# A change to a kernel

A Trainium2 kernel in Tile for eight cores. Each change is traced through the code before it is run; then its result is given, and at the end why.

## The inputs

From the reference program:

~~~python
D_MODEL = 1024
BATCH = 1
SEQ = 1024
DEPTH = 1
MEM_LEN = 256
EPS = 1e-6
CONV_WIDTH = 3
A_WIDTH = D_MODEL // 2
HEAD_DIM = 64
ATTN_WIDTH = D_MODEL // 2
N_Q_HEADS = ATTN_WIDTH // HEAD_DIM
N_KV_HEADS = N_Q_HEADS // 4
KV_WIDTH = N_KV_HEADS * HEAD_DIM
WINDOW = 128
BLOCK = 128
ROPE_THETA = 500000.0
ROT_DIM = HEAD_DIM // 4
MEM_HEADS = 4
MEM_HEAD_DIM = D_MODEL // 8
MEM_WIDTH = MEM_HEADS * MEM_HEAD_DIM
N_BRANCHES = 3
IN_SIZES = (A_WIDTH, A_WIDTH, A_WIDTH, A_WIDTH,
            ATTN_WIDTH, KV_WIDTH, KV_WIDTH, ATTN_WIDTH,
            MEM_WIDTH, MEM_WIDTH,
            N_BRANCHES * D_MODEL)
IN_WIDTH = sum(IN_SIZES)
kernel_name = "hybrid_gated_conv_swa_memxattn_block"
_drawn_inputs = setup_float32
def setup_float32(seed: int = 0) -> dict:
    key = jax.random.key(0)
    ks = jax.random.split(key, 14)
    f32 = jnp.float32
    nrm = lambda k, shape, fan_in: jax.random.normal(k, shape, f32) * (fan_in ** -0.5)
    gain = lambda k, shape: 1.0 + 0.05 * jax.random.normal(k, shape, f32)
    return {
        "x": jax.random.normal(ks[0], (BATCH, SEQ, D_MODEL), f32),
        "mem": jax.random.normal(ks[1], (BATCH, MEM_LEN, D_MODEL), f32),
        "g_pre": gain(ks[2], (DEPTH, D_MODEL)),
        "w_in": nrm(ks[3], (DEPTH, D_MODEL, IN_WIDTH), D_MODEL),
        "w_conv": nrm(ks[4], (DEPTH, CONV_WIDTH, A_WIDTH), CONV_WIDTH),
        "attn_sink": 0.5 * jax.random.normal(ks[5], (DEPTH, N_Q_HEADS), f32),
        "g_mem": gain(ks[6], (DEPTH, D_MODEL)),
        "w_mem_kv": nrm(ks[7], (DEPTH, D_MODEL, 2 * MEM_WIDTH), D_MODEL),
        "w_up_a": nrm(ks[8], (DEPTH, A_WIDTH, D_MODEL), A_WIDTH),
        "w_up_b": nrm(ks[9], (DEPTH, ATTN_WIDTH, D_MODEL), ATTN_WIDTH),
        "w_up_m": nrm(ks[10], (DEPTH, MEM_WIDTH, D_MODEL), MEM_WIDTH),
        "w_out": nrm(ks[11], (DEPTH, D_MODEL, D_MODEL), D_MODEL),
        "g_post": gain(ks[12], (DEPTH, D_MODEL)),
    }
def setup_float32(seed=0):
    import zlib
    import numpy as np
    out = dict(_drawn_inputs(seed))
    spreads = {}
    factors = {'attn_sink': 64.0, 'g_mem': 8.0, 'w_up_b': 5.012}
    for name, (base, spread) in spreads.items():
        noise = np.random.default_rng([zlib.crc32(name.encode()), seed]).standard_normal(out[name].shape)
        drawn = base * np.exp(spread * noise) if base else spread * noise
        out[name] = __import__('jax').numpy.asarray(drawn.astype(out[name].dtype))
    for name, factor in factors.items():
        out[name] = (out[name] * factor).astype(out[name].dtype)
    return out
def setup_inputs():
    return {k: jnp.asarray(v).astype(jnp.bfloat16) for k, v in setup_float32(0).items()}
~~~

## The kernel

This version passes the check below.

~~~python
import numpy as np
import ml_dtypes
from contextlib import ExitStack
import concourse.bass as bass
from concourse import mybir
from concourse.libnrt import (
    PhysicalAddress,
    get_dma_mask_from_physical,
    logical_to_physical_core_id,
)
F32 = mybir.dt.float32
BF = mybir.dt.bfloat16
ALU = mybir.AluOpType
ACTF = mybir.ActivationFunctionType
AX = mybir.AxisListType
Pool = mybir.EngineType.Pool
SP = mybir.EngineType.SP
PE = mybir.EngineType.PE
ACT = mybir.EngineType.Activation
DVE = mybir.EngineType.DVE
NW = 4
NWARM = 9
WAVES = [(0, 64), (64, 32), (96, 32)]
NV = len(WAVES)
TWS = sorted({n for _, n in WAVES})
GROUPS = [list(range(8))]
def input_shard_spec():
    tok = ("core_b", "core_a")
    return {
        "x": (None, tok, None),
        "mem": (None, tok, None),
        "w_conv": (None, None, "hbm"),
        "attn_sink": (None, "hbm"),
        "w_up_a": (None, None, "hbm"),
        "w_up_b": (None, None, "hbm"),
        "w_up_m": (None, None, "hbm"),
    }
SEG = dict(ab=0, ac=512, ax=1024, az=1536, q=2048, k=2560, v=2688, bz=2816,
           mq=3328, mz=3840, g0=4352, g1=5376, g2=6400)
def _tables():
    bf = ml_dtypes.bfloat16
    inv = np.power(500000.0, -np.arange(8, dtype=np.float64) * (2.0 / 16))
    ang = np.arange(1024, dtype=np.float64)[None, :] * inv[:, None]
    c = np.ones((64, 1024)); s = np.zeros((64, 1024))
    c[0:8] = np.cos(ang); c[8:16] = np.cos(ang)
    s[0:8] = -np.sin(ang); s[8:16] = np.sin(ang)
    NEG = -1e30
    tab = np.ones((4, 128, 1282))
    i = np.arange(128)[:, None]; j = np.arange(128)[None, :]
    for t in range(4):
        for half in (0, 64):
            tab[t, half:half + 64, 0:256] = c[:, t * 256:t * 256 + 256]
            tab[t, half:half + 64, 256:512] = s[:, t * 256:t * 256 + 256]
        for b in range(2):
            n = t * 2 + b
            m = np.zeros((128, 384))
            m[:, 0:128] = np.where(j >= i, 0.0, NEG) if n > 0 else NEG
            m[:, 256:384] = np.where(j <= i, 0.0, NEG) if n < 7 else NEG
            tab[t, :, 512 + b * 384:512 + b * 384 + 384] = m
    tab[0, :, 1280] = 0.0
    tab[3, :, 1281] = 0.0
    perm = np.zeros((128, 128))
    for b in (0, 64):
        for k in range(8):
            perm[b + k + 8, b + k] = 1.0
            perm[b + k, b + k + 8] = 1.0
    dup = np.zeros((128, 256))
    e = np.eye(64)
    dup[0:64, 0:64] = e; dup[0:64, 64:128] = e
    dup[0:64, 128:192] = perm[0:64, 0:64]; dup[0:64, 192:256] = perm[0:64, 0:64]
    sums = []
    for tw in TWS:
        m = np.zeros((128, 128))
        for i in range(128):
            m[i, i % tw::tw] = 1.0
        sums.append(m)
    consts = np.concatenate([perm, dup, *sums], axis=1).astype(bf)
    return np.eye(128).astype(bf), consts, tab.astype(bf)
def _tg(r):
    return (r // 2) % 2 * 2 + r // 4, r % 2
def _rank(t, g):
    t %= 4
    return t % 2 * 4 + t // 2 * 2 + g
def _phys(arm, r):
    base = arm.logical - arm.logical % 8
    return logical_to_physical_core_id(base + r, arm.node_id_4, trn_type="TRN2")
def _peer(arm, r, want=16, skip=0):
    ph = _phys(arm, r)
    mask = get_dma_mask_from_physical(arm.pa.phys, ph)
    engines = [e for e in range(16) if mask >> e & 1]
    m = sum(1 << e for e in engines[skip:skip + want])
    pa = PhysicalAddress.from_phys(ph)
    return pa, m
def kernel(tc, ins, outs):
    nc = tc.nc
    identT, constT, tabT = _tables()
    ident_d = nc.inline_tensor(identT, name="identd")
    con_d = nc.inline_tensor(constT, name="cond")
    tab_d = nc.inline_tensor(tabT, name="tabd")
    with ExitStack() as st:
        st.enter_context(tc.manual_schedule(engines={PE, ACT, DVE, Pool}))
        _kernel(tc, nc, ins, outs[0], st, ident_d, con_d, tab_d)
def _kernel(tc, nc, ins, out, st, ident_d, con_d, tab_d):
    x, mem = ins["x"], ins["mem"]
    w_in = ins["w_in"][0].rearrange("(k p) c -> p k c", p=128)
    wmkv = ins["w_mem_kv"][0].rearrange("(k p) c -> p k c", p=128)
    cp = st.enter_context(tc.sbuf_pool(name="const", bufs=1))
    wp = st.enter_context(tc.sbuf_pool(name="wts", bufs=1))
    sp = st.enter_context(tc.sbuf_pool(name="work", bufs=2))
    sm = st.enter_context(tc.sbuf_pool(name="small", bufs=6))
    pp = st.enter_context(tc.psum_pool(name="ps", bufs=1))
    def pj(shape=(128, 2, 256), dt=F32):
        return pp.tile(list(shape), dt, tag="pj", name="pj", bufs=3)
    def at(shape=(128, 512), dt=F32):
        return pp.tile(list(shape), dt, tag="at", name="at", bufs=4)
    def ovt(shape=(128, 256)):
        return pp.tile(list(shape), F32, tag="ov", name="ov", bufs=1)
    def w1(name, shape=(128, 2, 256)):
        return sp.tile(list(shape), BF, tag="w1", name=name, bufs=10)
    mm = nc.tensor.matmul
    dma = nc.sync.dma_start
    y_own = cp.tile([128, 6, 256], BF, name="yown")
    y_par = cp.tile([128, 6, 256], BF, name="ypar")
    m_mine = [cp.tile([128, 4, tw], BF, name=f"mmine{w}") for w, (_, tw) in enumerate(WAVES)]
    m_send = [cp.tile([128, 4, tw], BF, name=f"msend{w}") for w, (_, tw) in enumerate(WAVES)]
    m_par = [cp.tile([128, 4, tw], BF, name=f"mpar{w}") for w, (_, tw) in enumerate(WAVES)]
    gath = [[cp.tile([128, 256 // tw if tw < 64 else 4, 8 * tw], BF, name=f"gath{w}{i}") for i in range(tw // 32)]
            for w, (_, tw) in enumerate(WAVES)]
    res = [gt[0][:, 0, :] for gt in gath]
    kv = cp.tile([128, 2, 192], BF, name="kv")
    kvh = cp.tile([128, 2, 192], BF, name="kvh")
    csnd = cp.tile([128, 2, 2], BF, name="csnd")
    crcv = cp.tile([128, 2, 2], BF, name="crcv")
    mk_o = cp.tile([128, 2, 64], BF, name="mko")
    mv_o = cp.tile([64, 256], BF, name="mvo")
    mkT = cp.tile([128, 4, 2, 64], BF, name="mkT")
    mV = cp.tile([128, 2, 256], BF, name="mV")
    shared = [kvh, crcv, mkT, mV, y_par, *m_par, *sum(gath, [])]
    cc = st.enter_context(tc.collective(replica_groups=GROUPS, shared_outs=[s_[:] for s_ in shared], sems=5 + 3 * NV))
    xb = cp.tile([128, 2, 1024], BF, name="xb")
    for b in range(2):
        dma(out=xb[:, b, :], in_=x[0, b * 128:(b + 1) * 128, :])
    ident = cp.tile([128, 128], BF, name="ident")
    dma(out=ident[:], in_=ident_d[:, :])
    gT = cp.tile([128, 2, 8], F32, name="gT")
    zero = cp.tile([128, 512], BF, name="zero")
    nc.vector.memset(zero[:], 0.0)
    roots = cp.tile([128, 1], F32, name="roots")
    nc.scalar.activation(roots[:], zero[:, 0:1], ACTF.Sqrt)
    epsb = cp.tile([128, 1], F32, name="epsb")
    nc.vector.memset(epsb[:], 16e-6)
    neghalf = cp.tile([128, 1], F32, name="neghalf")
    nc.vector.memset(neghalf[:], -0.5)
    grow = cp.tile([16, 128], BF, name="grow")
    for i, nm in enumerate(("g_pre", "g_mem")):
        nc.gpsimd.dma_start(out=grow[i * 8:i * 8 + 8, :], in_=ins[nm][0].rearrange("(k p) -> k p", p=128))
    warm = ovt((128, 512))
    for _ in range(NWARM):
        mm(warm[:], zero[:, 0:128], zero[:], start=True, stop=True)
    gps = at((128, 16), BF)
    nc.tensor.transpose(gps[:], grow[:], ident[0:16, 0:16])
    pid = nc.sync.partition_id()
    g = pid % 2
    t = (pid // 2) % 2 * 2 + pid // 4
    pidv = nc.vector.partition_id()
    gv = pidv % 2
    gp = nc.gpsimd.partition_id() % 2
    w_kv = cp.tile([128, 8, 128], BF, name="wkv")
    con = cp.tile([128, 384 + 128 * len(TWS)], BF, name="con")
    perm, dupm, pairb = con[:, 0:128], con[:, 128:384], con[:, 384:]
    tab = cp.tile([128, 1282], BF, name="tab")
    cos, sin = tab[:, 0:256], tab[:, 256:512]
    mask = tab[:, 512:1280].rearrange("p (b k) -> p b k", b=2)
    edge = tab[:, 1280:1282]
    memb = cp.tile([64, 1024], BF, name="memb")
    gpost = {tw: cp.tile([128, 8 * tw], BF, name=f"gpost{tw}") for tw in TWS}
    xr = [cp.tile([128, 8 * tw], BF, name=f"xr{w}") for w, (_, tw) in enumerate(WAVES)]
    def l_kv(tl):
        for i, sg in enumerate(("k", "v")):
            dma(out=w_kv[:, :, i * 64:(i + 1) * 64], in_=w_in[:, :, bass.ds(g * 64 + SEG[sg], 64)])
    def l_con(tl):
        dma(out=con[:], in_=con_d[:, :])
    def l_in(seg, extra=0):
        wd = 512 if seg[0] == "g" else 256
        def f(tl):
            dma(out=tl[:].rearrange("p (k c) -> p k c", k=8),
                in_=w_in[:, :, bass.ds(SEG[seg] + g * wd + extra, 256)])
        return f
    def l_mem(o):
        def f(tl):
            dma(out=tl[:].rearrange("p (k c) -> p k c", k=8), in_=wmkv[:, :, bass.ds(g * 256 + o, 256)])
        return f
    def l_up(nm):
        def f(tl):
            tv = tl[:].rearrange("p (k c) -> p k c", k=4)
            for half in range(2):
                o = g * 256 if half == 0 else (1 - g) * 256
                dma(out=tv[:, half * 2:half * 2 + 2, :],
                    in_=ins[nm][0][bass.ds(o, 256), :].rearrange("(k p) c -> p k c", p=128))
        return f
    def l_out(i):
        def f(tl):
            o = (g * 512 if i < 2 else (1 - g) * 512) + (i % 2) * 256
            dma(out=tl[:].rearrange("p (k c) -> p k c", k=2),
                in_=ins["w_out"][0][bass.ds(o, 256), :].rearrange("(k p) c -> p k c", p=128))
        return f
    def l_memx(tl):
        dma(out=memb[:], in_=mem[0, :, :])
    def l_tab(tl):
        dma(out=tab[:], in_=tab_d[bass.ds(t, 1), :, :].rearrange("o p c -> (o p) c"))
    def l_gpost(tw):
        def f(tl):
            cw = 8 * tw
            for n in range(128 // tw):
                dma(out=gpost[tw][n * tw:(n + 1) * tw, :],
                    in_=ins["g_post"][0:1, n * cw:(n + 1) * cw].broadcast_to([tw, cw]))
        return f
    def l_xr(w):
        def f(tl):
            t0, tw = WAVES[w]
            cw = 8 * tw
            for n in range(128 // tw):
                dma(out=xr[w][n * tw:(n + 1) * tw, :], in_=x[0, bass.ds(g * 128 + t0, tw), n * cw:(n + 1) * cw])
        return f
    plan = [("-", l_kv), ("q", l_in("q")), ("-", l_con), ("ax", l_in("ax")), ("-", l_memx), ("-", l_tab),
            ("ac", l_in("ac")), ("bz", l_in("bz")), ("mk", l_mem(0)), ("mv", l_mem(512)),
            ("mq", l_in("mq")), ("mz", l_in("mz")), ("az", l_in("az"))]
    gl = {(b, d2): (f"g{b}{d2}", l_in(f"g{b}", d2 * 256)) for d2 in range(2) for b in range(3)}
    ul = [(f"up{i}", l_up(n_)) for i, n_ in enumerate(("w_up_a", "w_up_b", "w_up_m"))]
    ol = [(f"o{i}", l_out(i)) for i in range(4)]
    plan += [gl[0, 0], ("ab", l_in("ab")), ("-", l_gpost(32)), ul[0], gl[1, 0], ul[1], ("-", l_xr(1)), gl[2, 0], gl[2, 1],
             ("-", l_gpost(64)), ("-", l_xr(0)), gl[0, 1], ul[2], ("-", l_xr(2)), gl[1, 1]]
    W = {}
    plan.reverse()
    def more():
        while plan:
            nm, f = plan.pop()
            if nm == "-":
                f(None)
                continue
            if nm[0] == "o" or nm[0] == "u" or nm == "g21":
                W[nm] = cp.tile([128, 2048], BF, name=f"w{nm}")
                f(W[nm])
                continue
            W[nm] = wp.tile([128, 2048], BF, name="w", bufs=NW)
            f(W[nm])
            return
    for _ in range(NW):
        more()
    def w8(nm):
        return W[nm][:].rearrange("p (k c) -> p k c", k=8)
    def rpow(sa, sb, P, eps=1e-6):
        ms = sm.tile([128, 1], F32, name="ms")
        if sb is None:
            nc.vector.tensor_scalar(ms[0:P], sa, 1.0 / 1024, eps, ALU.mult, ALU.add)
        else:
            nc.vector.tensor_scalar(ms[0:P], sa, sb, 1.0 / 1024, ALU.add, ALU.mult)
        r = sm.tile([128, 1], F32, name="rstd")
        nc.gpsimd.tensor_tensor(r[0:P], ms[0:P], neghalf[0:P], ALU.pow)
        return r
    hT = cp.tile([128, 8, 256], BF, name="hT")
    mnT = cp.tile([128, 8, 64], BF, name="mnT")
    def gb(i, k0, n, w):
        return gT[:, i, k0:k0 + n].unsqueeze(2).to_broadcast([128, n, w])
    sab = []
    for b in range(2):
        ssa = sm.tile([128, 1], F32, name="ssa")
        ssb = sm.tile([128, 1], F32, name="ssb")
        junk = sp.tile([128, 1024], BF, name="junk")
        nc.scalar.activation(junk[:, 0:512], xb[:, b, 0:512], ACTF.Square, accum_out=ssa[:])
        nc.vector.tensor_tensor_reduce(junk[:, 512:1024], xb[:, b, 512:1024], xb[:, b, 512:1024], 1.0 / 1024, 1e-6,
                                       ALU.mult, ALU.add, ssb[:])
        rt = sm.tile([128, 1], F32, name="rt")
        nc.scalar.activation(rt[:], ssa[:], ACTF.Sqrt, scale=1.0 / 1024, bias=ssb[:])
        sab.append(rt)
    dgx = []
    for b in range(2):
        r = sm.tile([128, 1], F32, name="rx")
        nc.vector.reciprocal(r[:], sab[b][:])
        dg = sp.tile([128, 128], BF, name="dgx")
        nc.vector.tensor_scalar(dg[:], ident[:], r[:], None, ALU.mult)
        dgx.append(dg)
    nc.scalar.copy(gT[:].rearrange("p a k -> p (a k)"), gps[:])
    for b in range(2):
        for kp in range(4):
            pt = (pj if kp < 3 else at)((128, 2, 128)) if b == 0 else at((128, 2, 128)) if kp < 3 else pj((128, 2, 128))
            for k in range(2):
                kk = kp * 2 + k
                mm(pt[:, k, :], xb[:, b, kk * 128:(kk + 1) * 128], dgx[b][:], start=True, stop=True)
            dst = hT[:, kp * 2:kp * 2 + 2, b * 128:(b + 1) * 128]
            if kp == 2 or (b, kp) == (0, 3):
                for k in range(2):
                    nc.scalar.activation(dst[:, k, :], pt[:, k, :], ACTF.Copy, scale=gT[:, 0, kp * 2 + k:kp * 2 + k + 1])
            else:
                nc.vector.tensor_tensor(dst, pt[:], gb(0, kp * 2, 2, 128), ALU.mult)
    sinkb = cp.tile([128, 4], F32, name="sinkb")
    nc.gpsimd.dma_start(out=sinkb[:], in_=ins["attn_sink"][0:1, :].broadcast_to([128, 4]))
    wcv = cp.tile([128, 2, 3], F32, name="wcv")
    for c in range(2):
        nc.gpsimd.dma_start(out=wcv[:, c, :],
                            in_=ins["w_conv"][0, :, c * 128:(c + 1) * 128].rearrange("j p -> p j"))
    cur = {}
    def half(nm, c):
        if c == 0:
            cur[nm] = pj()
        p, w = cur[nm], w8(nm)
        for k in range(8):
            mm(p[:, c, :], w[:, k, c * 128:(c + 1) * 128], hT[:, k, :], start=(k == 0), stop=(k == 7))
        if c == 1:
            more()
        return p
    def silu_post(nm, dst):
        def f(z):
            th = w1("th")
            nc.scalar.activation(th[:], z[:], ACTF.Tanh, scale=0.5)
            nc.vector.scalar_tensor_tensor(dst[:], th[:], 1.0, z[:], ALU.add, ALU.mult)
        return f
    def put(arm, sem, want, *jobs, local=False):
        m, pieces = 0xffff, []
        for peer, dst, src in jobs:
            pa, pm_ = _peer(arm, peer)
            m &= pm_
            pieces.append(([bass.Src(src)],
                           [bass.Dst(dst, rid=pa.rid, pnc=pa.pnc, write_sem=cc.sems[sem].sem)]))
        m = sum(1 << e for e in [e for e in range(16) if m >> e & 1][:want])
        kw = dict(local_sem=cc.sems[4 + 3 * NV]) if local else {}
        cc.remote_dma_fused([bass.RemoteDMATransfer(pieces=pieces, dma_engine_mask=m)], **kw)
        return m.bit_count()
    p = pj()
    for k in range(8):
        mm(p[:, 0, :], w_kv[:, k, :], hT[:, k, :], start=(k == 0), stop=(k == 7))
    raw = cp.tile([128, 256], BF, name="rawkv")
    nc.scalar.copy(raw[:], p[:, 0, :])
    half("q", 0)
    kd = at((128, 2, 256))
    mm(kd[:, 0, :], dupm[0:64, 0:128], raw[0:64, :], start=True, stop=True)
    mm(kd[:, 1, :], dupm[0:64, 128:256], raw[0:64, :], start=True, stop=True)
    vt = at((128, 2, 64), BF)
    for b in range(2):
        nc.tensor.transpose(vt[:, b, :], raw[64:128, b * 128:(b + 1) * 128], ident[64:128, 64:128])
    pq = half("q", 1)
    nc.scalar.copy(kv[:, :, 128:192], vt[:])
    rawq = cp.tile([128, 2, 256], BF, name="rawq")
    nc.scalar.activation(rawq[:], pq[:], ACTF.Copy, scale=0.125)
    mst = sm.tile([128, 3], F32, name="mst")
    junkm = sp.tile([128, 1024], BF, name="junk")
    nc.vector.tensor_tensor_reduce(junkm[0:64, 0:512], memb[:, 0:512], memb[:, 0:512], 1.0 / 1024, 1e-6, ALU.mult, ALU.add,
                                   mst[0:64, 0:1])
    nc.scalar.activation(junkm[0:64, 512:1024], memb[:, 512:1024], ACTF.Square, accum_out=mst[0:64, 1:2])
    nc.scalar.activation(mst[0:64, 2:3], mst[0:64, 1:2], ACTF.Sqrt, scale=1.0 / 1024, bias=mst[0:64, 0:1])
    rm = sm.tile([128, 1], F32, name="rm")
    nc.vector.reciprocal(rm[0:64], mst[0:64, 2:3])
    dgm = sp.tile([64, 64], BF, name="dgm")
    nc.vector.tensor_scalar(dgm[:], ident[0:64, 0:64], rm[0:64], None, ALU.mult)
    dgl = sp.tile([64, 64], BF, name="dgl")
    nc.vector.scalar_tensor_tensor(dgl[:], ident[0:64, 0:64], rm[0:64], dgm[:], ALU.mult, ALU.subtract)
    ra = sp.tile([128, 256], BF, name="ra")
    nc.vector.tensor_tensor(ra[:], cos, kd[:, 0, :], ALU.mult)
    rb = sp.tile([128, 256], BF, name="rb")
    nc.vector.tensor_tensor(rb[:], sin, kd[:, 1, :], ALU.mult)
    nc.vector.tensor_tensor(kv[:, :, 0:128], ra[:].rearrange("p (b q) -> p b q", b=2),
                            rb[:].rearrange("p (b q) -> p b q", b=2), ALU.add)
    for arm in tc.SwitchCoreId([Pool], n=256):
        c, h = _tg(arm.logical % 8)
        put(arm, 0, 8, (_rank(c - 1, h), kvh[:, 1, :], kv[:, 0, :]), (_rank(c + 1, h), kvh[:, 0, :], kv[:, 1, :]))
    half("ax", 0)
    pu = half("ax", 1)
    ub = cp.tile([128, 2, 256], BF, name="ub")
    nc.scalar.copy(ub[:], pu[:])
    nc.scalar.activation(roots[:], epsb[:], ACTF.Exp)
    pm = pj((128, 8, 64))
    for k in range(8):
        mm(pm[:, k, :], memb[:, k * 128:(k + 1) * 128], dgm[:], start=True, stop=False)
        mm(pm[:, k, :], memb[:, k * 128:(k + 1) * 128], dgl[:], start=False, stop=True)
    nc.vector.tensor_tensor(mnT[:], pm[:], gb(1, 0, 8, 64), ALU.mult)
    qa = w1("qa")
    cosb = cos.unsqueeze(1).to_broadcast([128, 2, 256])
    sinb = sin.unsqueeze(1).to_broadcast([128, 2, 256])
    nc.vector.tensor_tensor(qa[:], rawq[:], cosb, ALU.mult)
    pr = at((128, 2, 256))
    for c in range(2):
        mm(pr[:, c, :], perm, rawq[:, c, :], start=True, stop=True)
    qb = w1("qb")
    nc.vector.tensor_tensor(qb[:], sinb, pr[:], ALU.mult)
    qT = cp.tile([128, 2, 256], BF, name="qT")
    nc.vector.tensor_tensor(qT[:], qa[:], qb[:], ALU.add)
    half("ac", 0)
    pc = half("ac", 1)
    cu = cp.tile([128, 2, 258], BF, name="cu")
    nc.vector.tensor_tensor(cu[:, :, 1:257], ub[:], pc[:], ALU.mult)
    nc.gpsimd.tensor_copy(csnd[:, 0, :], cu[:, :, 1])
    nc.gpsimd.tensor_copy(csnd[:, 1, :], cu[:, :, 256])
    SWt = [[cp.tile([128, 385], F32, name=f"SW{h}{b}") for b in range(2)] for h in range(4)]
    for h in range(4):
        for b in range(2):
            nc.gpsimd.tensor_scalar(SWt[h][b][:, 384:385], sinkb[:, h:h + 1], -1.0, None, ALU.mult)
    for arm in tc.SwitchCoreId([Pool], n=256):
        c, h = _tg(arm.logical % 8)
        put(arm, 2, 8, (_rank(c - 1, h), crcv[:, 1, :], csnd[:, 0, :]), (_rank(c + 1, h), crcv[:, 0, :], csnd[:, 1, :]))
    def mem_k():
        pk = pj((128, 2, 64))
        for h in range(2):
            for k in range(8):
                mm(pk[:, h, :], w8("mk")[:, k, h * 128:(h + 1) * 128], mnT[:, k, :], start=(k == 0), stop=(k == 7))
        more()
        nc.scalar.copy(mk_o[:], pk[:])
    def mem_v():
        pv = pj((128, 256))
        for k in range(8):
            mm(pv[0:64, :], mnT[:, k, :], w8("mv")[:, k, :], start=(k == 0), stop=(k == 7))
        more()
        nc.scalar.copy(mv_o[:], pv[0:64, :])
    def mem_send():
        for arm in tc.SwitchCoreId([Pool], n=256):
            i, h = _tg(arm.logical % 8)
            js = []
            for d in range(4):
                js.append((_rank(i + d, h), mkT[:, i, :, :], mk_o[:]))
                js.append((_rank(i + d, h), mV[(i % 2) * 64:(i % 2) * 64 + 64, i // 2, :], mv_o[:]))
            put(arm, 1, 8, *js)
    szb = cp.tile([128, 2, 256], BF, name="szb")
    szm = cp.tile([128, 2, 256], BF, name="szm")
    sza = cp.tile([128, 2, 256], BF, name="sza")
    mqT = cp.tile([128, 2, 256], BF, name="mqT")
    y2 = cp.tile([128, 2, 256], BF, name="y2")
    y3 = cp.tile([128, 2, 256], BF, name="y3")
    gate = cp.tile([128, 4, 3, 256], BF, name="gate")
    def mq_post(z):
        nc.scalar.activation(mqT[:], z[:], ACTF.Copy, scale=128.0 ** -0.5)
    def ab_post(z):
        nc.vector.tensor_tensor(y3[:], y2[:], z[:], ALU.mult)
        nc.vector.tensor_tensor(y_own[:, 0:2, :], y3[:], sza[:], ALU.mult)
    def gate_post(b, d2):
        def f(z):
            gt = gate[:, d2 * 2:d2 * 2 + 2, b, :]
            nc.scalar.activation(gt, z[:], ACTF.Tanh, scale=0.5)
            nc.vector.tensor_scalar(gt, gt, 1.0, None, ALU.add)
        return f
    fill = [("mq", mq_post), ("mz", silu_post("mz", szm)), ("az", silu_post("az", sza)), ("g00", gate_post(0, 0)),
            ("ab", ab_post)]
    fill += [(f"g{b}{d2}", gate_post(b, d2)) for b, d2 in ((1, 0), (2, 0), (0, 1), (2, 1), (1, 1))]
    fill.reverse()
    def fa():
        if fill:
            half(fill[-1][0], 0)
    def fb():
        if fill:
            nm, post = fill.pop()
            z = half(nm, 1)
            return lambda: post(z)
        return lambda: None
    tap = [cp.tile([128, 2, 256], BF, name=f"tap{j}") for j in range(3)]
    def conv_edge():
        cc.wait_inc(cc.sems[2], 16, acquire=[crcv[:]])
        nc.gpsimd.tensor_tensor(cu[:, :, bass.ds(0, 2, step=257)], crcv[:].rearrange("p s c -> p c s"),
                                edge.unsqueeze(1).to_broadcast([128, 2, 2]), ALU.mult)
    def conv_tap(j):
        for c in range(2):
            nc.vector.tensor_scalar(tap[j][:, c, :], cu[:, c, j:j + 256], wcv[:, c, j:j + 1], None, ALU.mult)
        if j != 1:
            dst = y2 if j == 2 else tap[1]
            nc.gpsimd.tensor_tensor(dst[:], tap[1][:], tap[j][:], ALU.add)
    def diag(den):
        rd = sm.tile([128, 1], F32, name="rd")
        nc.vector.reciprocal(rd[:], den)
        dg = sp.tile([128, 128], BF, name="dgw", bufs=4)
        nc.vector.tensor_scalar(dg[:], ident[:], rd[:], None, ALU.mult)
        return dg
    def blk(j):
        return kvh[:, 0, :] if j == 0 else (kvh[:, 1, :] if j == 3 else kv[:, j - 1, :])
    class Win:
        ov = None
        def __init__(self, c, b):
            self.c, self.b = c, b
        def S(self):
            c, b = self.c, self.b
            self.s = [at(), at()]
            for j in (1, 0, 2):
                for hh in range(2):
                    r = slice(hh * 64, hh * 64 + 64)
                    mm(self.s[hh][:, j * 128:(j + 1) * 128], qT[r, c, b * 128:(b + 1) * 128],
                       blk(b + j)[r, 0:128], start=True, stop=True)
        def M(self):
            self.nm = []
            for hh in range(2):
                S = SWt[self.c * 2 + hh][self.b]
                nm = sm.tile([128, 1], F32, name="nmw")
                nc.vector.tensor_tensor_reduce(S[:, 0:384], self.s[hh][:, 0:384], mask[:, self.b, :], -1.0,
                                               S[:, 384:385], ALU.add, ALU.min, nm[:])
                self.nm.append(nm)
            self.P, self.den = [], []
        def E(self, hh):
            P = sp.tile([128, 385], BF, name="Pw", bufs=4)
            den = sm.tile([128, 1], F32, name="denw")
            nc.scalar.activation(P[:], SWt[self.c * 2 + hh][self.b][:], ACTF.Exp, bias=self.nm[hh][:], scale=-1.0,
                                 accum_out=den[:])
            self.P.append(P)
            self.den.append(den)
        def D(self):
            self.dg = [diag(self.den[hh][:]) for hh in range(2)]
        def T(self):
            self.pt = [at(), at()]
            for hh in range(2):
                for j in range(3):
                    mm(self.pt[hh][:, j * 128:(j + 1) * 128], self.P[hh][:, j * 128:(j + 1) * 128], self.dg[hh][:],
                       start=True, stop=True)
            self.PT = []
        def C(self, hh):
            PT = sp.tile([128, 384], BF, name="PTw", bufs=6)
            nc.scalar.copy(PT[:], self.pt[hh][:, 0:384])
            self.PT.append(PT)
        def V(self):
            c, b = self.c, self.b
            if b == 0:
                Win.ov = ovt()
            for j in range(3):
                for hh in range(2):
                    mm(Win.ov[hh * 64:hh * 64 + 64, b * 128:(b + 1) * 128], blk(b + j)[:, 128:192],
                       self.PT[hh][:, j * 128:(j + 1) * 128], start=(j == 0), stop=(j == 2))
            if b == 1:
                nc.vector.tensor_tensor(y_own[:, 2 + c, :], szb[:, c, :], Win.ov[:], ALU.mult)
    class Mem:
        def __init__(self, h):
            self.h = h
        def S(self):
            self.s = at((128, 2, 256))
            for b in range(2):
                mm(self.s[:, b, :], mqT[:, self.h, b * 128:(b + 1) * 128], mkT[:, :, self.h, :], start=True, stop=True)
        def M(self):
            self.nm = sm.tile([128, 2], F32, name="nm")
            nc.vector.tensor_reduce(self.nm[:], self.s[:], AX.X, ALU.max, negate=True)
            self.P, self.den = [], []
        def E(self, b):
            P = sp.tile([128, 256], BF, name="Pm")
            den = sm.tile([128, 1], F32, name="denm")
            nc.scalar.activation(P[:], self.s[:, b, :], ACTF.Exp, bias=self.nm[:, b:b + 1], accum_out=den[:])
            self.P.append(P)
            self.den.append(den)
        def D(self):
            self.dg = [diag(self.den[b][:]) for b in range(2)]
        def T(self):
            self.pt = at((128, 2, 2, 128))
            for b in range(2):
                for j in range(2):
                    mm(self.pt[:, j, b, :], self.P[b][:, j * 128:(j + 1) * 128], self.dg[b][:], start=True, stop=True)
        def C(self, i):
            if i == 0:
                self.PT = w1("PTm")
                nc.scalar.copy(self.PT[:], self.pt[:].rearrange("p j b q -> p j (b q)"))
        def V(self):
            ov = ovt()
            h = self.h
            for j in range(2):
                mm(ov[:], mV[:, j, h * 128:(h + 1) * 128], self.PT[:, j, :], start=(j == 0), stop=(j == 1))
            nc.vector.tensor_tensor(y_own[:, 4 + h, :], szm[:, h, :], ov[:], ALU.mult)
    cc.wait_inc(cc.sems[0], 16, acquire=[kvh[:]])
    units = [Win(0, 0), Win(0, 1), Win(1, 0), Win(1, 1), Mem(0), Mem(1)]
    half("bz", 0)
    zb = half("bz", 1)
    post = lambda: silu_post("bz", szb)(zb)
    for i in range(len(units) + 2):
        u = units[i] if i < len(units) else None
        v = units[i - 1] if 0 < i <= len(units) else None
        if i == 2:
            conv_edge()
        if 2 < i < 6:
            conv_tap((1, 0, 2)[i - 3])
        if i == 4:
            cc.wait_inc(cc.sems[1], 32, acquire=[mkT[:], mV[:]])
        if u:
            u.S()
        if v:
            v.D()
        if i == 0:
            mem_k()
        elif v:
            fa()
        if u:
            u.M()
        if 0 < i < 7:
            post()
        if i > 1:
            units[i - 2].V()
        if v:
            v.T()
        if u:
            u.E(0)
            u.E(1)
        if v:
            v.C(0)
            v.C(1)
        if 0 < i < 7:
            post = lambda: None
        if i == 0:
            mem_v()
            mem_send()
        elif v:
            post = fb()
    for arm in tc.SwitchCoreId([Pool], n=256):
        put(arm, 3, 16, ((arm.logical % 8) ^ 1, y_par[:], y_own[:]))
    cc.wait_inc(cc.sems[3], 16, acquire=[y_par[:]])
    post()
    left = [nm for nm, _ in reversed(fill)]
    while plan:
        more()
    late = list(ol)
    def gates(grp, nms):
        hv = hT[:].rearrange("p k (h q) -> p k h q", h=2)[:, :, :, grp * 64:grp * 64 + 64]
        for nm in nms:
            b, d2 = int(nm[1]), int(nm[2])
            z = pj((128, 2, 2, 64))
            for c in range(2):
                for k in range(8):
                    mm(z[:, c, :, :], w8(nm)[:, k, c * 128:(c + 1) * 128], hv[:, k, :, :], start=(k == 0), stop=(k == 7))
            gt = gate[:, d2 * 2:d2 * 2 + 2, b, :].rearrange("p d (h q) -> p d h q", h=2)[:, :, :, grp * 64:grp * 64 + 64]
            nc.scalar.activation(gt, z[:], ACTF.Tanh, scale=0.5)
            nc.vector.tensor_scalar(gt, gt, 1.0, None, ALU.add)
            if grp == 0:
                nm_, f = late.pop(0)
                W[nm_] = cp.tile([128, 2048], BF, name=f"w{nm_}")
                nc.vector.memset(W[nm_][:, 0:1], 0.0)
                f(W[nm_])
    pairf = cp.tile([128, len(TWS), 128], F32, name="pairf")
    nc.scalar.copy(pairf[:], pairb.rearrange("p (a b) -> p a b", b=128))
    def up(w):
        t0, TW = WAVES[w]
        gw = gate[:].rearrange("p d b (h q) -> p (d b) h q", h=2)[:, :, :, t0:t0 + TW]
        m3 = sp.tile([128, 4, 3, 2, TW], BF, name="m3")
        a = sp.tile([128, 4, 2, TW], BF, name="macc")
        ue = sp.tile([128, 4, 3, 2, TW], BF, name="ue")
        def merge(d0, n):
            ds = slice(d0, d0 + n)
            if w:
                hs = ((m_send[w], bass.ds(1 - gv, 1)), (m_mine[w], bass.ds(gv, 1)))
                for i, (_, h) in enumerate(hs):
                    nc.vector.tensor_tensor(a[:, ds, i:i + 1, :], m3[:, ds, 0, h, :], m3[:, ds, 1, h, :], ALU.add)
                for i, (dst, h) in enumerate(hs):
                    nc.vector.tensor_tensor(dst[:, ds, :].unsqueeze(2), a[:, ds, i:i + 1, :], m3[:, ds, 2, h, :], ALU.add)
                return
            nc.vector.tensor_tensor(a[:, ds], m3[:, ds, 0, :, :], m3[:, ds, 1, :, :], ALU.add)
            for eng, dst, hv in ((nc.vector, m_send[w], 1 - gv), (nc.gpsimd, m_mine[w], gp)):
                eng.tensor_tensor(dst[:, ds, :].unsqueeze(2), a[:, ds, bass.ds(hv, 1), :],
                                  m3[:, ds, 2, bass.ds(hv, 1), :], ALU.add)
        def fl(t, d0, n):
            return t[:, d0:d0 + n].rearrange("p d b h q -> p (d b) h q")
        for d0 in range(4):
            p3 = pj((128, 3, 2, TW))
            for d in range(d0, d0 + 1):
                for b in range(3):
                    for kk in range(4):
                        src = y_own if kk < 2 else y_par
                        mm(p3[:, (d - d0) * 3 + b, :, :], W[f"up{b}"][:, kk * 512 + d * 128:kk * 512 + (d + 1) * 128],
                           src[:, b * 2 + kk % 2, :].rearrange("p (h q) -> p h q", h=2)[:, :, t0:t0 + TW],
                           start=(kk == 0), stop=(kk == 3))
            yield
            if (w, d0) == (2, 3):
                nc.vector.tensor_tensor(fl(m3, 3, 1), gw[:, 9:12, :, :], p3[:], ALU.mult)
            else:
                nc.scalar.copy(fl(ue, d0, 1), p3[:])
                g0 = 0 if w and d0 == 1 else d0
                if not w or d0:
                    nc.vector.tensor_tensor(fl(m3, g0, d0 + 1 - g0), gw[:, g0 * 3:d0 * 3 + 3, :, :],
                                            fl(ue, g0, d0 + 1 - g0), ALU.mult)
            if w == 0:
                merge(d0, 1)
            yield
        if w:
            merge(0, 4)
        for arm in tc.SwitchCoreId([Pool], n=256):
            put(arm, 4 + w, 16, ((arm.logical % 8) ^ 1, m_par[w][:], m_send[w][:]), local=True)
        cc.wait_inc(cc.sems[4 + w], 16, acquire=[m_par[w][:]])
    po = [None] * NV
    def outp(w, part, ks=range(4)):
        TW = WAVES[w][1]
        CW, G = 8 * TW, 128 // TW
        if part == 0 and ks[0] == 0:
            po[w] = at((128, CW))
        src = (m_mine if part == 0 else m_par)[w]
        for k in ks:
            kk = part * 4 + k
            for n in range(G):
                o = (kk % 2) * 1024 + n * CW
                mm(po[w][n * TW:(n + 1) * TW, :], src[:, k, :], W[f"o{kk // 2}"][:, o:o + CW],
                   start=(kk == 0), stop=(kk == 7))
    sq, rr, pgs = {}, {}, {}
    def fin_a(w):
        CW = 8 * WAVES[w][1]
        ss = sm.tile([128, 1], F32, name="ss")
        junk = sp.tile([128, CW], BF, name="junk2")
        nc.scalar.activation(junk[:], po[w][:], ACTF.Square, accum_out=ss[:])
        sq[w] = ss
    def fin_b(w):
        pss = ovt((128, 1))
        mm(pss[:], pairf[:, TWS.index(WAVES[w][1]), :], sq[w][:], start=True, stop=True)
        if w == 0:
            rr[w] = rpow(pss[:], None, 128, 16e-6)
            return
        rms = sm.tile([128, 1], F32, name="rms")
        nc.scalar.activation(rms[:], pss[:], ACTF.Sqrt, scale=1.0 / 1024, bias=epsb[:])
        rr[w] = sm.tile([128, 1], F32, name="rinv")
        nc.vector.reciprocal(rr[w][:], rms[:])
    def fin_g(w):
        pgs[w] = sp.tile([128, 8 * WAVES[w][1]], F32, name="pg")
        nc.vector.tensor_tensor(pgs[w][:], po[w][:], gpost[WAVES[w][1]][:], ALU.mult)
    def fin_c(w):
        nc.vector.scalar_tensor_tensor(res[w], pgs[w][:], rr[w][:], xr[w][:], ALU.mult, ALU.add)
        gather(w)
    def send_res(arm, w):
        ns = len(gath[w])
        rank = arm.logical % 8
        tt, hh = _tg(rank)
        slot = tt * 2 + hh
        i = slot * ns // 8
        n = 0
        if rank:
            n = put(arm, 4 + NV + 2 * w + i, 16, (0, gath[w][i][:, slot - i * 8 // ns, :], res[w]), local=True)
        if w == NV - 1:
            cc.wait_inc(cc.sems[4 + 3 * NV], (n + 16) * NV, acquire_for_writing=[m_send[w][:]], block_collective=True)
    def gather(w):
        for arm in tc.SwitchCoreId([Pool], n=256):
            send_res(arm, w)
    def stores():
        for arm in tc.SwitchCoreId([Pool, SP, ACT], n=256):
            if arm.logical % 8:
                continue
            for w, (t0, TW) in enumerate(WAVES):
                CW, G = 8 * TW, 128 // TW
                outv = out[0].rearrange("(r p) c -> p r c", p=128)[t0:t0 + TW]
                ns = len(gath[w])
                per = 8 // ns
                for i in range(ns):
                    senders = [r_ for r_ in range(1, 8) if _tg(r_)[0] * 2 // per == i]
                    cc.wait_inc(cc.sems[4 + NV + 2 * w + i], sum(16 if r_ < 4 else 8 for r_ in senders),
                                acquire=[gath[w][i][:]])
                    for n in range(G):
                        q = (nc.gpsimd if w == 0 else nc.scalar) if n >= G // 2 else nc.sync
                        q.dma_start(out=outv[:, i * per:(i + 1) * per, n * CW:(n + 1) * CW],
                                    in_=gath[w][i][n * TW:(n + 1) * TW, :, :])
    def run(gen, n=99):
        for _ in zip(range(n), gen):
            pass
    gates(0, left)
    run(up(0))
    gates(1, left[:2])
    outp(0, 0)
    outp(0, 1)
    fin_a(0)
    fin_g(0)
    gates(1, left[2:3])
    fin_b(0)
    fin_c(0)
    gates(1, left[3:])
    run(up(1))
    run(up(2))
    nc.scalar.activation(roots[:], epsb[:], ACTF.Sqrt)
    outp(1, 0)
    outp(1, 1)
    fin_a(1)
    fin_g(1)
    outp(2, 0)
    fin_b(1)
    fin_c(1)
    outp(2, 1)
    fin_a(2)
    fin_g(2)
    fin_b(2)
    fin_c(2)
    stores()
~~~

## The check

Each version is built for the chip and then run in the instruction-level simulator with its race detector on. The run must end, and the outputs must be finite and agree with the reference within bounds. A version can fail by a data race, a semaphore race, a deadlock, NaN or inf, wrong values, a read of memory that it has not written, or a refusal by the build. The simulator fills memory that was never written with NaN and refuses most reads of bytes that still belong to an earlier tile. Tile gives a tile its slot at its first write; tiles of one tag take their slots in the order in which the code first writes them, while other ready work may be reordered; a deadlock over slots is found when the kernel is built. The race detector takes semaphore waits and drains, with what follows from them, as order. Queue order serves between TensorE's matmuls and transposes, except in the row-tile case below; on another engine it does not order a compute instruction's write after an earlier compute instruction's read, whatever the distance. It also counts as data races, when nothing orders them, two engines on one PSUM bank and 32-partition quadrant, reads included; two matmuls from different row tiles of one tiling mode into one bank and quadrant; and two Pool instructions in which different Q7 cores both read or both write the same 16 partitions, the cores being counted from each operand's start partition. A wait on an engine's compute instruction covers its earlier compute instructions. Most reads of SBUF or PSUM bytes last written under another tensor's name are refused, padding included.

## Change 1, to the kernel above

~~~diff
--- before.py
+++ after.py
@@ -132,7 +132,7 @@
     csnd = cp.tile([128, 2, 2], BF, name="csnd")
     crcv = cp.tile([128, 2, 2], BF, name="crcv")
     mk_o = cp.tile([128, 2, 64], BF, name="mko")
-    mv_o = cp.tile([64, 256], BF, name="mvo")
+    mv_o = cp.tile([128, 128], BF, name="mvo")
     mkT = cp.tile([128, 4, 2, 64], BF, name="mkT")
     mV = cp.tile([128, 2, 256], BF, name="mV")
     shared = [kvh, crcv, mkT, mV, y_par, *m_par, *sum(gath, [])]
@@ -405,18 +405,23 @@
         more()
         nc.scalar.copy(mk_o[:], pk[:])
     def mem_v():
-        pv = pj((128, 256))
+        pv = pj((128, 128))
         for k in range(8):
-            mm(pv[0:64, :], mnT[:, k, :], w8("mv")[:, k, :], start=(k == 0), stop=(k == 7))
+            for h in range(2):
+                mm(pv[h * 64:h * 64 + 64, :], mnT[:, k, :], w8("mv")[:, k, h * 128:h * 128 + 128],
+                   start=(k == 0), stop=(k == 7))
         more()
-        nc.scalar.copy(mv_o[:], pv[0:64, :])
+        nc.scalar.copy(mv_o[:], pv[:])
     def mem_send():
         for arm in tc.SwitchCoreId([Pool], n=256):
             i, h = _tg(arm.logical % 8)
             js = []
             for d in range(4):
                 js.append((_rank(i + d, h), mkT[:, i, :, :], mk_o[:]))
-                js.append((_rank(i + d, h), mV[(i % 2) * 64:(i % 2) * 64 + 64, i // 2, :], mv_o[:]))
+                r0 = (i % 2) * 64
+                for e in range(2):
+                    js.append((_rank(i + d, h), mV[r0:r0 + 64, i // 2, e * 128:e * 128 + 128],
+                               mv_o[e * 64:e * 64 + 64, :]))
             put(arm, 1, 8, *js)
     szb = cp.tile([128, 2, 256], BF, name="szb")
     szm = cp.tile([128, 2, 256], BF, name="szm")
@@ -620,8 +625,6 @@
                 W[nm_] = cp.tile([128, 2048], BF, name=f"w{nm_}")
                 nc.vector.memset(W[nm_][:, 0:1], 0.0)
                 f(W[nm_])
-    pairf = cp.tile([128, len(TWS), 128], F32, name="pairf")
-    nc.scalar.copy(pairf[:], pairb.rearrange("p (a b) -> p a b", b=128))
     def up(w):
         t0, TW = WAVES[w]
         gw = gate[:].rearrange("p d b (h q) -> p (d b) h q", h=2)[:, :, :, t0:t0 + TW]
@@ -653,8 +656,9 @@
                            src[:, b * 2 + kk % 2, :].rearrange("p (h q) -> p h q", h=2)[:, :, t0:t0 + TW],
                            start=(kk == 0), stop=(kk == 3))
             yield
-            if (w, d0) == (2, 3):
-                nc.vector.tensor_tensor(fl(m3, 3, 1), gw[:, 9:12, :, :], p3[:], ALU.mult)
+            if w and d0 == 3:
+                for h in (bass.ds(1 - gv, 1), bass.ds(gv, 1)):
+                    nc.vector.tensor_tensor(m3[:, 3, :, h, :], gw[:, 9:12, h, :], p3[:, :, h, :], ALU.mult)
             else:
                 nc.scalar.copy(fl(ue, d0, 1), p3[:])
                 g0 = 0 if w and d0 == 1 else d0
@@ -685,13 +689,14 @@
     sq, rr, pgs = {}, {}, {}
     def fin_a(w):
         CW = 8 * WAVES[w][1]
-        ss = sm.tile([128, 1], F32, name="ss")
+        ss = sm.tile([128, 1], BF, name="ss")
         junk = sp.tile([128, CW], BF, name="junk2")
         nc.scalar.activation(junk[:], po[w][:], ACTF.Square, accum_out=ss[:])
         sq[w] = ss
     def fin_b(w):
         pss = ovt((128, 1))
-        mm(pss[:], pairf[:, TWS.index(WAVES[w][1]), :], sq[w][:], start=True, stop=True)
+        tw = TWS.index(WAVES[w][1])
+        mm(pss[:], pairb[:, tw * 128:tw * 128 + 128], sq[w][:], start=True, stop=True)
         if w == 0:
             rr[w] = rpow(pss[:], None, 128, 16e-6)
             return
~~~

### Trace

1. Hunks in order.
 - `mv_o` goes from `[64, 256]` to `[128, 128]` BF in `cp`: 512 B to 256 B per partition.
 - `mem_v`: `pv` becomes `(128, 128)` F32 on tag `pj`, with 16 matmuls in two column halves and a full copy to `mv_o`.
 - `mem_send`: the V block goes as two pieces per destination on `cc.sems[1]`, so 12 pieces instead of 8.
 - `pairf` and its ScalarE copy are removed (2 × 128 × 4 = 1024 B freed).
 - `up`: for waves 1 and 2 with `d0 == 3`, two VectorE multiplies read `p3` with a register-held `h`, writing `m3[:, 3, :, h, :]`.
 - `fin_a`: `ss` is BF. `fin_b`: the stationary operand is a slice of `pairb`.

2. `mem_v`: do two open accumulation groups in one bank clear each other? The order is k=0 h=0 (start), k=0 h=1 (start), k=1 h=0, and so on to k=7 h=1 (stop). Output h=0 covers partitions 0-63 and h=1 covers 64-127. The Trainium skill's PSUM page says a starting matmul clears the written bits of the bank only on the 32-partition quadrants it writes. The h=1 start clears quadrants 2 and 3; the h=0 sum sits in 0 and 1. The groups stay apart.

3. Is this a row-tile conflict? Both matmuls contract over all 128 partitions of `mnT` and of `w8("mv")`, so the row position is the same and only the column position differs (0 and 64). The skill allows different column tiles in one bank on disjoint partitions. M is 64, N is 128, and the 512 B output fits the bank. `nc.scalar.copy(mv_o[:], pv[:])` reads 128 partitions, all written by the two halves. The Tile dependency on the last matmul orders the copy.

4. Layout through the send: row `h*64 + tok` of `mv_o` holds token `tok`, column `h*128 + c`. The send maps `mv_o[e*64:e*64+64, :]` to `mV[r0:r0+64, i//2, e*128:e*128+128]`. For i=0, r0=0 and the slot is 0; for i=3, r0=64 and the slot is 1. Over e=0,1 the same 256 columns as before are filled, each once. The reader `mV[:, j, h*128:(h+1)*128]` finds head h of token block j unchanged.

5. Semaphore 1: does the third piece per destination change the count of 32? The increment code inside `remote_dma_fused` is not printed, so the constants must decide. In the kv put, each core receives one piece from each of two senders and waits for 16, giving 8 per sender. `stores()` counts 16 engines from ranks below 4 and 8 from the others, so a same-half peer offers 16 and a cross-half peer 8. In `mem_send` the destinations are the core itself, one same-half core and the two cross-half cores of the kv put. The latter two share 8 engines, since the kv put reaches 8, so the intersection is taken as 8; the self mask is not printed. Four senders each delivering two pieces would give 4 × 2 × 8 = 64 if every piece counted. The wait is 32 = 4 × 8, which fits one increment per engine per destination. By that count three pieces still give 8 per sender, and 32 remains the full total.

6. Do the new pieces read bytes not yet written? `mv_o` is written whole by the copy in `mem_v()`, and `mem_send()` follows it in the code. Pieces have 64 partitions, divisible by 8 engines, with rows of 256 B. Total rows grow from 768 to 1024, or 128 per engine. No later write to `mv_o` exists.

7. `up`, shapes: `m3` is `[128, 4, 3, 2, TW]`, so `m3[:, 3, :, h, :]` is `[128, 3, 1, TW]`. `gw[:, 9:12, h, :]` is `[128, 3, 1, TW]`. `p3[:, :, h, :]` from `(128, 3, 2, TW)` is the same. One input is PSUM and one SBUF, legal for VectorE. The output is BF in SBUF. `gv` comes from `nc.vector.partition_id()`, so the register belongs to the issuing engine.

8. Is either half of `m3[:, 3]` left unwritten? For gv=0 the loop writes h=1 then h=0; for gv=1, h=0 then h=1. Both halves are covered. `merge(0, 4)` comes after the generator's last trip and reads `m3[:, ds, b, h, :]` on the same engine; the RAW pair is under Tile's tracking. Gate columns 9:12 were finished by the `gates(1, ...)` calls before `run(up(1))`.

9. Wave 1 now leaves `ue[:, 3]` unwritten. Trips: d0=0 copies only; d0=1 multiplies 0..1 from `ue`; d0=2 multiplies index 2; d0=3 takes the new branch. No read reaches index 3. Wave 0 has `w` equal to 0, so it stays in the else branch for d0=3. The removed ScalarE read of `p3` leaves VectorE as the only reader of that bank, ordered after its matmuls.

10. `fin_b`: `TWS` is [32, 64], so `tw` is 0 or 1 and the slice is 0:128 or 128:256 of `pairb`, which is `con[:, 384:640]`. Those columns hold `sums`, zeros and ones exact in BF, loaded by `l_con`. The name `tw` is local to `fin_b`. Both operands are now BF, so no mixed-dtype matmul arises, and the output `pss` is F32. The removed copy ordered only `pairf`; its remaining source `con` still carries its DMA dependency.

11. Accuracy of BF `ss`: each partial is rounded once, by at most about 2^-9 relative. All terms are positive, so the total carries at most that, and the inverse square root about 2^-10, or 0.1 percent. The result is written to BF `gath` slots, whose rounding is 2^-9. Values stay close. Overflow is not possible, as BF has the fp32 exponent range.

12. Is a BF `accum_out` legal? The skill's activation-table page states that the accumulator adds fp32 results, and that operands in bf16 or fp32 and the accumulator output work alike. The sum is thus kept in fp32 and narrowed at the write to SBUF. A builder refusal of a narrow accumulator output cannot be ruled out from the printed lines: every other `accum_out` here is F32, and no line relaxes a precision check. The Trainium skill does not say that such a check covers ACTIVATE.

13. Weighing: no fault is certain. The strongest danger is a build refusal at the BF `accum_out`; the next is the increment count of semaphore 1, which the arithmetic of step 5 supports at 32. The riskiest new access is the register-indexed write of `m3[:, 3, :, h, :]`, closed by the pair `(bass.ds(1 - gv, 1), bass.ds(gv, 1))`, which covers both halves. The forecast is a pass.

Verdict before the run: it passes the check (chance of passing: 66 in 100).

### Result

The version was refused by the build.

~~~text
ValueError: Not accumulating in float32! This might be a precision bug. Fix or silence `with nc.allow_low_precision(reason=...):`
~~~

## Trying a fix

Step 12 found this fault: the message prints no tile name or number, but "Not accumulating in float32!" fits only `ss`, the one BF `accum_out`. An F32 `ss` narrowed by a separate copy keeps `pairf` removed and the matmul BF on both sides.

~~~diff
--- before.py
+++ after.py
@@ -690,8 +690,10 @@
     def fin_a(w):
         CW = 8 * WAVES[w][1]
-        ss = sm.tile([128, 1], BF, name="ss")
+        ss = sm.tile([128, 1], F32, name="ss")
         junk = sp.tile([128, CW], BF, name="junk2")
         nc.scalar.activation(junk[:], po[w][:], ACTF.Square, accum_out=ss[:])
-        sq[w] = ss
+        sh = sm.tile([128, 1], BF, name="ssh")
+        nc.scalar.copy(sh[:], ss[:])
+        sq[w] = sh
     def fin_b(w):
         pss = ovt((128, 1))
~~~

Every `accum_out` is F32 again, and the matmul in `fin_b` takes BF on both sides. The copy depends on its accumulator through Tile, and six slots of `ssh` cover three waves at a tiny space cost. The rounding stays near 2^-9. The refusal may have hidden a fault in the count of 32 for three pieces on semaphore 1 or in the register-indexed halves of `m3`; both look sound, so a pass is likely. Chance of passing: 77 in 100.

The patched version passed the check.

The run confirms that an F32 `ss` clears the refusal and that `sh`, rounded to BF, stays within the bounds; the patched version was not run on a chip. The patch cures the fault and leaves the builder's check on. It gives up the direct BF accumulator output for one more ScalarE copy per wave, and keeps the rest of the change. No other `accum_out` needs mending. The try's figure of 2^-9 for the rounding is too small: BF keeps 8 significant bits, so rounding to nearest can err by up to about 2^-8 relative.

## Why change 1 failed

The builder refuses a non-float32 accumulator output of `nc.scalar.activation` unless the call stands inside `nc.allow_low_precision(reason=...)`; the message itself names this allowance. Before the change `ss` was F32, so the check had nothing to object to. The Trainium skill's page on ScalarE activation tables has the engine add fp32 results, so on that account only the stored sum was narrowed. The build's refusal leaves no program, so nothing reaches a chip.

The trace in hindsight. Step 12 reached the deciding line and left it open. It took the page on activation tables too widely: that page has the operands and the accumulator output work the same whichever table is read, which is not to say that the builder accepts a BF accumulator output like an F32 one. The step's own observation was the evidence against the change: every other `accum_out` is F32, and the new one stands under no allowance.

Step 13 then ranked the refusal as the strongest danger and still forecast a pass; that forecast is false. Step 11 also errs, in its numbers: one rounding to BF can be off by about 2^-8, not 2^-9, so the inverse square root can be off by about 2^-9, or 0.2 percent, and the BF `gath` slots round by up to about 2^-8. Its conclusion that the values stay close held in the patched run.

Step 5 took the `cc.sems[1]` count of 32 to be one increment per engine per destination. The patched version keeps the three pieces and the wait of 32 and passed, so the count held in the simulator; the increment code is not printed. The 1024 rows of step 6 and the coverage of both halves of `m3[:, 3]` in step 8 hold on recount.

To carry over. When a change narrows the tile given to `accum_out`, check its dtype and look for an enclosing `nc.allow_low_precision(reason=...)`; that the engine sums in fp32 does not answer the builder's check on the output dtype. A float32 accumulator narrowed by a separate copy passes that check.
